# A change to a kernel

A Trainium2 kernel in raw Bass. Each change is traced through the code before it is run; then its result is given, and at the end why.

## The inputs

From the reference program:

~~~python
D_MODEL = 1024
BATCH = 1
SEQ = 512
DEPTH = 2
N_MIXERS = 2
N_A = (DEPTH + 1) // 2
N_B = DEPTH // 2
A_HEADS = 16
A_KV_HEADS = 4
A_GROUP = A_HEADS // A_KV_HEADS
A_HEAD_DIM = 64
A_QKV = A_HEADS * A_HEAD_DIM + 2 * A_KV_HEADS * A_HEAD_DIM
WINDOW = 128
BLK = 128
B_HEADS = 16
Q_LORA = 384
KV_LORA = 256
NOPE_DIM = 64
ROPE_DIM = 32
V_DIM = 64
B_IN = Q_LORA + KV_LORA + ROPE_DIM
ROPE_THETA = 10000.0
D_FF = int(math.ceil(8 * D_MODEL / 3 / 256) * 256)
EPS = 1e-6
NEG = -1e30
kernel_name = "hybrid_swa_sink_alibi_mla_swiglu_encoder"
_drawn_inputs = setup_inputs
def setup_inputs(seed: int = 0) -> dict:
    key = jax.random.key(seed)
    ks = jax.random.split(key, 20)
    def w(k, shape, fan_in):
        return jax.random.normal(k, shape, jnp.float32) * (fan_in ** -0.5)
    def gain(k, shape):
        return 1.0 + 0.02 * jax.random.normal(k, shape, jnp.float32)
    x = jax.random.normal(ks[0], (BATCH, SEQ, D_MODEL), jnp.float32)
    offset = jax.random.randint(ks[1], (BATCH, 1), 0, 1024, dtype=jnp.int32)
    positions = offset + jnp.arange(SEQ, dtype=jnp.int32)[None, :]
    return {
        "x": x,
        "positions": positions,
        "norm_mix": gain(ks[2], (DEPTH, D_MODEL)),
        "norm_ffn": gain(ks[3], (DEPTH, D_MODEL)),
        "a_w_qkv": w(ks[4], (N_A, D_MODEL, A_QKV), D_MODEL),
        "a_sink": 0.5 * jax.random.normal(ks[5], (N_A, A_HEADS), jnp.float32),
        "a_w_o": w(ks[6], (N_A, A_HEADS * A_HEAD_DIM, D_MODEL), A_HEADS * A_HEAD_DIM),
        "b_w_in": w(ks[7], (N_B, D_MODEL, B_IN), D_MODEL),
        "b_g_q": gain(ks[8], (N_B, Q_LORA)),
        "b_g_kv": gain(ks[9], (N_B, KV_LORA)),
        "b_w_uq": w(ks[10], (N_B, Q_LORA, B_HEADS * (NOPE_DIM + ROPE_DIM)), Q_LORA),
        "b_w_ukv": w(ks[11], (N_B, KV_LORA, B_HEADS * (NOPE_DIM + V_DIM)), KV_LORA),
        "b_w_o": w(ks[12], (N_B, B_HEADS * V_DIM, D_MODEL), B_HEADS * V_DIM),
        "ffn_w_gu": w(ks[13], (DEPTH, D_MODEL, 2 * D_FF), D_MODEL),
        "ffn_w_down": w(ks[14], (DEPTH, D_FF, D_MODEL), D_FF),
        "final_norm": gain(ks[15], (D_MODEL,)),
    }
def setup_inputs(seed=0):
    import zlib
    import numpy as np
    out = dict(_drawn_inputs(seed))
    spreads = {}
    factors = {'norm_mix': 5.948,
     'norm_ffn': 2.866,
     'a_sink': 5.193,
     'b_g_q': 8.0,
     'b_g_kv': 8.0,
     'final_norm': 2.86}
    for name, (base, spread) in spreads.items():
        noise = np.random.default_rng([zlib.crc32(name.encode()), seed]).standard_normal(out[name].shape)
        drawn = base * np.exp(spread * noise) if base else spread * noise
        out[name] = __import__('jax').numpy.asarray(drawn.astype(out[name].dtype))
    for name, factor in factors.items():
        out[name] = (out[name] * factor).astype(out[name].dtype)
    return out
~~~

## The kernel

This version passes the check below. Parts that the changes do not touch are left out, as marked.

~~~python
from contextlib import ExitStack
import numpy as np
import concourse.bass as bass
from concourse import mybir
F32 = mybir.dt.float32
F32R = mybir.dt.float32r
I32 = mybir.dt.int32
ALU = mybir.AluOpType
ACT = mybir.ActivationFunctionType
AX_X = mybir.AxisListType.X
P = 128
D = 1024
KD = D // P
T = 512
NT = T // P
HEADS = 16
GROUPS = 4
HG = HEADS // GROUPS
HD = 64
WINDOW = 128
QL, KVL, ROPE, NOPE = 384, 256, 32, 64
B_IN = QL + KVL + ROPE
QK = NOPE + ROPE
DFF = 2816
FB = DFF // P
HALF = FB // 2
EPS = 1e-6
MASKED = -1e36
SLOT = HALF * P
# ... lines 30 to 32 left out
C_HALF = 2 * HALF + KD
# ... lines 34 to 38 left out
W_COLS = KD * P
W_DOWN = HALF * P
W_LAT = 2 * B_IN
W_UQ = QL // P * HG * QK
# ... lines 43 to 75 left out
def build(nc, x, positions, norm_mix, norm_ffn, a_w_qkv, a_sink, a_w_o, b_w_in, b_g_q, b_g_kv,
          b_w_uq, b_w_ukv, b_w_o, ffn_w_gu, ffn_w_down, final_norm, out):
    ctx = ExitStack()
    with ctx:
# ... lines 80 to 141 left out
        f_hi, f_lo, gate_t, gate_s, hid = region(ot_start, [
            ("f_hi", [P, HALF, T], F32R), ("f_lo", [P, HALF, T], F32R),
# ... lines 144 to 148 left out
        bq_hi, bq_lo, bk_hi, bk_lo = region(x_start, [
            ("bq_hi", [P, HG, T], F32R), ("bq_lo", [P, HG, T], F32R),
            ("bk_hi", [P, HG, T], F32R), ("bk_lo", [P, HG, T], F32R)])
        cq_hi, cq_lo, ckv_hi, ckv_lo, q_n, bv_hi, bv_lo, s_b, bpt_hi, bpt_lo, rope_a = region(scratch, [
            ("cq_hi", [P, QL // P, T], F32R), ("cq_lo", [P, QL // P, T], F32R),
            ("ckv_hi", [P, KVL // P, T], F32R), ("ckv_lo", [P, KVL // P, T], F32R),
            ("q_n", [P, NT, HG * QK], F32),
# ... lines 156 to 159 left out
        krope_t = ss1
# ... lines 161 to 212 left out
        exp_ready = sem("exp_ready")
# ... lines 214 to 221 left out
        latn_ready = sem("latn_ready")
# ... lines 223 to 225 left out
        krope_pool = sem("krope_pool")
# ... lines 227 to 240 left out
        def raw_part(s, cols, kv):
            w = w_raw[s][:, 0:cols]
            return w if not kv else w.rearrange("p (b c d) -> p b c d", c=2, d=HD)
        def split_part(w, s, cols, kv):
            w = w[s][:, 0:cols]
# ... lines 246 to 253 left out
        U_DOWN0 = U_FFN0 + C_HALF + 2 * HALF
        U_DOWN1 = U_FFN1 + C_HALF + 2 * HALF
# ... lines 256 to 267 left out
        uq_v = b_w_uq[0].rearrange("(k p) (g n) -> p k g n", p=P, n=HG * QK)
# ... lines 269 to 271 left out
        def _(sp):
            def load(c2, s, src, cols):
                if not (isinstance(c2, int) and c2 == 0):
                    wait(sp, w_ready, 2 * c2 + s - 1)
                dst = w_raw[s][:, 0:src.shape[1] * cols].rearrange("p (k n) -> p k n", n=cols)
# ... lines 277 to 296 left out
            with sp.Fori(0, GROUPS) as g:
                for s in range(2):
                    load(C_Q // 2 + g, s, qkv_v[:, :, 2 * g + s, :], P)
            def load_wo(layer, c0):
                with sp.Fori(0, KD // 2) as i:
                    for s in range(2):
                        load(c0 // 2 + i, s, wo_v[layer][:, :, 2 * i + s, :], P)
            def load_ffn(layer, c0):
                for half in range(2):
                    c2 = c0 // 2 + half * C_HALF // 2
                    with sp.Fori(0, HALF) as j:
                        load(c2 + j, 0, gu_v[layer][:, :, half * HALF + j, :], P)
                        load(c2 + j, 1, gu_v[layer][:, :, FB + half * HALF + j, :], P)
                    with sp.Fori(0, KD // 2) as i:
                        for s in range(2):
                            load(c2 + HALF + i, s,
                                 down_v[layer][:, half * HALF:(half + 1) * HALF, 2 * i + s, :], P)
# ... lines 314 to 320 left out
            with sp.Fori(0, GROUPS) as g:
                load(C_B // 2 + g, 0, uq_v[:, :, g, :], HG * QK)
# ... lines 323 to 334 left out
        def _(pool):
            def w_split_hi(c2, s, cols, kv=False):
                wait(pool, w_in[s], 16 * c2 + 16)
                if not (isinstance(c2, int) and c2 == 0):
                    wait(pool, w_used, 2 * c2 + s - 1)
                pool.tensor_scalar(split_part(w_hi, s, cols, kv), raw_part(s, cols, kv), 1.0, 1.0, ALU.mult, ALU.mult) \
                    .then_inc(w_hi_ready, 1)
            def sum_squares(n, m, b, first=False):
                wait(pool, sq_ready, n.base + m + 1)
                if first:
# ... lines 345 to 357 left out
            w_split_hi(0, 0, W_COLS)
            w_split_hi(0, 1, W_COLS)
            sum_squares(norms[0], 0, 0, first=True)
# ... lines 361 to 364 left out
            with pool.Fori(1, KD // 2) as i:
# ... lines 366 to 372 left out
            w_split_hi(C_V // 2, 1, 4 * GROUPS * HD)
            w_split_hi(C_Q // 2, 0, W_COLS)
# ... lines 375 to 380 left out
                                   pattern=[[-1, nk * P]], channel_multiplier=1).then_inc(near_p, 1)
                pool.wait_ge(near_p, NT + 2 * qb + 1)
                pool.affine_select(out=view, in_=view, compare_op=ALU.is_ge, fill=MASKED, base=WINDOW + gap,
                                   pattern=[[1, nk * P]], channel_multiplier=-1).then_inc(near_p, 1)
            w_split_hi(C_Q // 2, 1, W_COLS)
            pool.wait_ge(near_p, 3 * NT)
            pool.wait_ge(pool_consts, 2 + HEADS)
            pool.wait_ge(vec_consts, 6)
            def a_group(g, last=False):
                wait(pool, s_free, S_A + 16 * g)
                pool.tensor_copy(par[:], par_all[:, g, :]).then_inc(par_ready, 1)
                wait(pool, par_ready, g + 1)
                wait(pool, pt_done, T_A + A_TG * g)
                for b in range(2):
                    pool.tensor_copy(s_a[:, b, :, 0:1], par[:, HG:2 * HG].unsqueeze(2)).then_inc(sinkcol_ready, 1)
                def make_bias(u):
                    nk = A_KB[u // HG][1]
                    if u >= 2:
                        wait(pool, s_free, S_A + 16 * g + u - 1)
                    pool.tensor_scalar(bias[:, u % 2, 0:nk * P], near[:, u // HG, 0:nk * P],
                                       par[:, u % HG:u % HG + 1], 1.0, ALU.mult, ALU.mult).then_inc(bias_ready, 1)
                make_bias(0)
                for u in range(16):
                    n, hd = u // HG, u % HG
                    nk = A_KB[n][1]
                    if u + 2 < 16 and u % 2 == 0:
                        make_bias(u + 2)
                    wait(pool, rsum_ready, 16 * g + u + 1)
                    view = s_a[:, n % 2, hd, 1:1 + nk * P]
                    pool.tensor_scalar(view, view, stat[:, 2, u % 8:u % 8 + 1], 1.0, ALU.mult, ALU.mult) \
                        .then_inc(p_ready, 1)
                    if u == 3:
                        w_split_hi(C_Q // 2 + 1 + g, 1, W_COLS)
                    if u == 12 and not last:
                        w_split_hi(C_Q // 2 + 2 + g, 0, W_COLS)
            w_split_hi(C_Q // 2 + 1, 0, W_COLS)
            with pool.Fori(0, GROUPS - 1) as g:
                a_group(g)
            a_group(GROUPS - 1, last=True)
            def wo_phase(n, c0):
                for s in range(2):
                    w_split_hi(c0 // 2 + 1, s, W_COLS)
                    sum_squares(n, s, s, first=s == 0)
                with pool.Fori(1, KD // 2) as i:
                    for s in range(2):
                        w_split_hi(c0 // 2 + 1 + i, s, W_COLS)
                        sum_squares(n, 2 * i + s, s)
# ... lines 428 to 443 stand in the diff
                    for s in range(2):
                        if cols:
                            w_split_hi(c2 + HALF + 1 + i, s, cols)
                        if n is not None:
                            sum_squares(n, 2 * i + s, s, first=first and s == 0)
                pair(0, W_DOWN, first=True)
                with pool.Fori(1, KD // 2 - 1) as i:
                    pair(i, W_DOWN)
                pair(KD // 2 - 1, next_cols)
            wo_phase(norms[1], C_WOA)
            ffn_half(0, 0, None, W_COLS)
            pool.wait_ge(pos_in, 16)
            for i in range(ROPE // 2):
                pool.memset(inv_f[:, i:i + 1], float(INV_FREQ[i])).then_inc(pool_consts, 1)
            ffn_half(0, 1, norms[2], W_LAT)
            w_split_hi(C_LAT // 2 + 1, 0, W_LAT)
            w_split_hi(C_LAT // 2 + 1, 1, W_LAT)
            w_split_hi(C_B // 2, 0, W_UQ)
            w_split_hi(C_B // 2, 1, W_UKV, kv=True)
            pool.wait_ge(lrs_step, LRS_KV)
            for t in range(NT):
                view = lat[:, t, QL:QL + KVL]
# ... lines 466 to 477 stand in the diff
                    view = s_b[:, u // 4 % 2, u % 4, :]
                    pool.tensor_scalar(view, view, stat[:, 2, u % 8:u % 8 + 1], 1.0, ALU.mult, ALU.mult) \
                        .then_inc(p_ready, 1)
                    if u == 3:
                        w_split_hi(C_B // 2 + 1 + g, 0, cols0)
                    if u == 7:
                        w_split_hi(C_B // 2 + 1 + g, 1, cols1, kv=cols0 == W_UQ)
            with pool.Fori(0, GROUPS - 1) as g:
                b_group(g, W_UQ, W_UKV)
            b_group(GROUPS - 1, W_COLS, W_COLS)
            wo_phase(norms[3], C_WOB)
            ffn_half(1, 0, None, W_COLS)
            ffn_half(1, 1, norms[4], 0)
        @block.scalar
        def _(act):
            def split_x(n, m, b, src=None):
                src = h[:, m, :] if src is None else src
                wait(act, n.block_sem, n.block_base + m + 1)
                if n.gain is not None:
                    act.activation(x_hi[:, m, :], src, ACT.Copy, scale=gains[:, n.gain, m, :]) \
                        .then_inc(x_hi_ready, 1)
                if n.number or not isinstance(m, int):
                    wait(act, ss_ready, n.base + m - 1)
                act.activation(n.sq[:, b, :], src, ACT.Square).then_inc(sq_ready, 1)
            def rms(n):
                act.wait_ge(ms_ready, n.number + 1)
                act.activation(ms_n[:, 1, :], ms_n[:, 0, :], ACT.Sqrt).then_inc(rms_n, 1)
            act.wait_ge(gain_in, 16)
            for s in range(2):
                split_x(norms[0], s, s)
            with act.Fori(1, KD // 2) as i:
                for s in range(2):
                    split_x(norms[0], 2 * i + s, s)
            rms(norms[0])
            act.wait_ge(w_used, C_V + 2)
            act.wait_ge(rs_n_ready, 1)
            for t in range(NT):
                act.activation(v_all[:, t, :], banks[t][:, 0:GROUPS * HD], ACT.Copy, scale=rs_n[:, 2 * t:2 * t + 1]) \
                    .then_inc(s_free, 16 // NT)
            def a_k_hi(g, first=False):
                if not first:
                    wait(act, s_done, 16 * g)
                for b in range(2):
                    act.activation(kp_hi[b * HD:(b + 1) * HD, b, :], k_dup[b * HD:(b + 1) * HD, g, :], ACT.Copy) \
                        .then_inc(kp_hi_ready, 1)
            v_by_group = v_all[:].rearrange("p t (g d) -> p t g d", g=GROUPS)
            def a_v_hi(g, first=False):
                if not first:
                    wait(act, o_done, 4 * g)
                act.activation(av_hi[:, :, HD:2 * HD], v_by_group[:, :, g, :], ACT.Copy).then_inc(v_hi_ready, 1)
            def a_q_hi(g, i, first=False):
                if not first:
# ... lines 530 to 534 left out
            a_k_hi(0, first=True)
            a_q_hi(0, 0, first=True)
            a_q_hi(0, 1, first=True)
            act.wait_ge(s_free, S_A)
            a_v_hi(0, first=True)
            def a_group(g, last):
                def expo(u):
                    n, hd = u // HG, u % HG
# ... lines 543 to 545 left out
                    view = s_a[:, n % 2, hd, 0:1 + A_KB[n][1] * P]
# ... lines 547 to 599 left out
            with act.Fori(0, GROUPS - 1) as g:
                a_group(g, False)
            a_group(GROUPS - 1, True)
            def wo_phase(n):
                with act.Fori(0, KD // 2) as i:
# ... lines 605 to 607 left out
            def ffn_half(layer, half, n):
                u0 = (U_FFN0, U_FFN1)[layer] + half * C_HALF
                j0 = (2 * layer + half) * HALF
                with act.Fori(0, HALF) as j:
# ... lines 612 to 615 left out
                if n is not None:
                    with act.Fori(0, KD // 2) as i:
# ... lines 618 to 633 left out
            def lat_squares(half):
                at, width = ((QL, KVL), (0, QL))[half]
                act.wait_ge((lat_kv_ready, lat_q_ready)[half], NT)
                for t in range(NT):
                    if half or t:
                        act.wait_ge(lsq_ready, half * NT + t)
                    col = t if half else NT + t
                    act.activation(lat_sq[:, 0:width], lat[:, t, at:at + width], ACT.Square, scale=width ** -0.5,
                                   accum_out=lat_stat[:, 0, col:col + 1]).then_inc(lsq_ready, 1)
            def b_pt_hi(unit, dst, scale):
                wait(act, pt_done, unit + 1)
                act.activation(dst, banks[3 + unit % 2][:], ACT.Copy, scale=scale).then_inc(pt_hi_ready, 1)
            b_pt_hi(T_BPRE, cq_hi[:, 0, :], g_q[:, 0:1])
            b_pt_hi(T_BPRE + 1, cq_hi[:, 1, :], g_q[:, 1:2])
            lat_squares(0)
            b_pt_hi(T_BPRE + 2, cq_hi[:, 2, :], g_q[:, 2:3])
            lat_squares(1)
            act.wait_ge(lrs_step, 2)
            act.activation(lat_stat[:, 1, :], lat_stat[:, 0, :], ACT.Sqrt).then_inc(lrms_ready, 1)
            def b_q_out(g, t):
                if t == 0 and not (isinstance(g, int) and g == 0):
                    wait(act, pt_done, T_B + B_TG * (g - 1))
                wait(act, proj_done, U_BG * g + t + 1)
                act.activation(q_n[:, t, :], banks[6 + t % 2][:, 0:HG * QK], ACT.Copy,
                               scale=q_scale[:, t:t + 1]).then_inc(proj_free, 1)
            def b_k_hi(g, i):
                wait(act, proj_done, U_BG * g + 4 + i + 1)
                for b in range(2):
                    act.activation(bk_hi[0:NOPE, 2 * i + b, :], banks[6 + i][b * HD:(b + 1) * HD, :], ACT.Copy) \
                        .then_inc(kp_hi_ready, 1)
            def b_q_hi(hd, base):
                wait(act, pt_done, base + hd + 1)
                act.activation(bq_hi[0:QK, hd, :], banks[3 + hd % 2][0:QK, :], ACT.Copy).then_inc(pt_hi_ready, 1)
            bv_hi_v = bv_hi[:].rearrange("p t a (s d) -> p (t a) s d", d=HD)
            def b_v_hi(g, i):
                wait(act, o_done, 4 * GROUPS + 2 * g)
                wait(act, proj_done, U_BG * g + 6 + i + 1)
                act.activation(bv_hi_v[:, 4 * i:4 * i + 4, ::2, :],
                               banks[6 + i][:].rearrange("p (t s d) -> p t s d", t=4, s=2), ACT.Copy) \
                    .then_inc(v_hi_ready, 1)
            act.wait_ge(lrs_step, LRS_Q)
            for t in range(3):
                b_q_out(0, t)
            for b in range(KVL // P):
                b_pt_hi(T_BPRE + 3 + b, ckv_hi[:, b, :], g_kv[:, b:b + 1])
            b_q_out(0, 3)
            act.wait_ge(pt_free, T_BPRE + 6)
            act.activation(bk_hi[NOPE:QK, 0, :], krope_t[NOPE:QK, :], ACT.Copy).then_inc(pt_hi_ready, 1)
            b_q_hi(0, T_BPRE + 6)
            act.activation(bk_hi[NOPE:QK, 1, :], krope_t[NOPE:QK, :], ACT.Copy).then_inc(krope_hi, 1)
            b_k_hi(0, 0)
            b_q_hi(1, T_BPRE + 6)
            b_q_hi(2, T_BPRE + 6)
# ... lines 687 to 692 stand in the diff
                    if u >= 8:
                        wait(act, pt_done, T_B + B_TG * g + 4 * (n - 1))
                    elif isinstance(g, int) and g == 0:
                        pass
                    else:
                        wait(act, pt_done, T_B + B_TG * g)
                    (wait if u else wait_on)(act, max_ready, 16 * g + u + 1)
                    act.activation(s_b[:, n % 2, u % 4, :], banks[u % 3][:], ACT.Exp, bias=stat[:, 0, u % 8:u % 8 + 1],
                                   accum_out=stat[:, 1, u % 8:u % 8 + 1]).then_inc(exp_ready, 1)
                def pt_hi(n, i):
                    wait(act, pt_done, T_B + B_TG * g + 4 * n + i + 1)
                    act.activation(bpt_hi[:, n % 2, i, :], banks[3 + i % 2][:], ACT.Copy).then_inc(pt_hi_ready, 1)
                def o_hi(pair):
                    wait(act, o_done, 4 * GROUPS + 2 * g + pair + 1)
                    act.activation(ot_hi[:, 2 * g + pair, :], banks[5][:], ACT.Copy).then_inc(o_hi_ready, 1)
                expo(0)
                expo(1)
                expo(2)
                expo(3)
                for n in range(HG):
                    if n < 3:
                        expo(4 * n + 4)
                        expo(4 * n + 5)
                        expo(4 * n + 6)
                        if n == 0:
                            expo(7)
                            b_v_hi(g, 0)
                        pt_hi(n, 0)
                        if n:
                            expo(4 * n + 7)
                        for i in range(1, 4):
                            if n == 0 and i == 2:
                                b_v_hi(g, 1)
                            if n == 2 and i < 3 and not last:
                                b_q_out(g + 1, i - 1)
                            pt_hi(n, i)
                        if n == 2:
                            o_hi(0)
                    else:
                        if not last:
                            b_q_out(g + 1, 2)
                            b_q_out(g + 1, 3)
                        for i in range(4):
                            pt_hi(n, i)
                            if i % 2 == 0 and not last:
                                b_k_hi(g + 1, i // 2)
                        if not last:
                            for hd in range(HG):
                                b_q_hi(hd, T_B + B_TG * g + 16)
                        o_hi(1)
            with act.Fori(0, GROUPS - 1) as g:
# ... lines 744 to 755 left out
        def _(pe):
# ... lines 757 to 760 left out
            def w_block(s, cols, k):
                return w_hi[s][:, k * cols:(k + 1) * cols], w_lo[s][:, k * cols:(k + 1) * cols]
            def project(c2, s, unit, unit_base, src_hi, src_lo, blocks=KD, ready=None):
                pe.wait_ge(w_ready, 2 * c2 + s + 1)
# ... lines 765 to 811 left out
            for s in range(2):
                pe.wait_ge(w_ready, C_V + s + 1)
                for t in range(NT):
# ... lines 815 to 818 left out
                    for k in range(4):
                        if s == 0:
                            cols = slice(k * GROUPS * HD, (k + 1) * GROUPS * HD)
                            wh, wl = v0_hi[:, cols], v0_lo[:, cols]
# ... lines 823 to 841 left out
            def a_group(g, last):
                def scores(u):
                    n, hd = u // HG, u % HG
# ... lines 845 to 847 left out
                    q = (slice(None), hd // 2, slice(n * P, (n + 1) * P))
                    k = (slice(None), hd % 2, slice(k0 * P, (k0 + nk) * P))
                    product(banks[u % 3][:, 0:nk * P], aq_hi[q], aq_lo[q], kp_hi[k], kp_lo[k], True, True) \
                        .then_inc(s_done, 1)
                def transposes(n, i):
                    unit = T_A + A_T0[n] + i
                    pe.wait_ge(pt_free, A_TG * g + unit - 1)
                    for j, hd in enumerate((0, 2, 1, 3)):
                        if i == 0:
                            pe.wait_ge(p_ready, 16 * g + 4 * n + (hd + 1 if j != 2 else 3))
                        last_ = pe.transpose(banks[3 + unit % 2][:, j * P:(j + 1) * P],
                                             s_a[:, n % 2, hd, 1 + i * P:1 + (i + 1) * P], ident[:])
# ... lines 860 to 918 left out
            with pe.Fori(0, GROUPS - 1) as g:
                a_group(g, False)
            a_group(GROUPS - 1, True)
            def wo_phase(c0, u0, o_count):
                pe.wait_ge(o_free, o_count)
                with pe.Fori(0, KD // 2) as i:
                    for s in range(2):
                        project(c0 // 2 + i, s, s, u0 + 2 * i, ot_hi, ot_lo)
            def ffn_half(layer, half, n, fin=None):
                c2 = ((C_FFN0, C_FFN1)[layer] + half * C_HALF) // 2
                u0 = (U_FFN0, U_FFN1)[layer] + half * C_HALF
                j0 = (2 * layer + half) * HALF
                if n is not None:
                    def part(c, bank, blocks):
                        if blocks[0] == 0:
                            pe.wait_ge(w_ready, 2 * c2 + c + 1)
# ... lines 935 to 950 left out
                else:
                    for j in range(2):
                        for s in range(2):
                            project(c2 + j, s, s, u0 + 2 * j, x_hi, x_lo)
                with pe.Fori(2, HALF) as j:
                    for s in range(2):
                        project(c2 + j, s, s, u0 + 2 * j, x_hi, x_lo)
                def down(i, s, first=False):
                    project(c2 + HALF + i, s, s, u0 + 2 * HALF + 2 * i, f_hi, f_lo, blocks=HALF,
                            ready=(lambda k: (f_ready, j0 + k + 1)) if first else None)
# ... lines 961 to 966 left out
                down(0, 0, first=True)
# ... lines 968 to 970 left out
                with pe.Fori(1, KD // 2) as i:
# ... lines 972 to 983 left out
            for c in range(4):
                pe.wait_ge(w_ready, C_LAT + c + 1)
                for t in range(NT):
# ... lines 987 to 991 left out
                    for kk in range(2):
# ... lines 993 to 997 left out
                        for half, (a, b) in enumerate(((0, QL), (QL, B_IN))):
                            last = product(banks[2 * t + half][:, 0:b - a], xh, xl, wh[:, a:b], wl[:, a:b],
# ... lines 1000 to 1013 left out
            def b_q(g, t):
# ... lines 1015 to 1017 left out
                for k in range(QL // P):
                    wh, wl = w_block(0, HG * QK, k)
                    ch, cl = cq_hi[:, k, t * P:(t + 1) * P], cq_lo[:, k, t * P:(t + 1) * P]
                    last = product(banks[6 + t % 2][:, 0:HG * QK], ch, cl, wh, wl, k == 0, k == QL // P - 1)
                last.then_inc(proj_done, 1)
            def b_k(g, i):
                if i == 0:
                    pe.wait_ge(w_ready, C_B + 2 * g + 2)
                pe.wait_ge(proj_free, U_B + U_BG * g + 4 + i - 1)
                for k in range(KVL // P):
                    wh, wl = (w[1][:, k * HG * HD + i * P:k * HG * HD + (i + 1) * P] for w in (w_hi, w_lo))
                    o = banks[6 + i][:]
                    first = pe.matmul(o, wl, ckv_hi[:, k, :], start=k == 0, stop=False)
                    if i == 0 and k == 0:
                        first.then_inc(w_used, 1)
                    pe.matmul(o, wh, ckv_lo[:, k, :], start=False, stop=False)
                    last = pe.matmul(o, wh, ckv_hi[:, k, :], start=False, stop=k == KVL // P - 1)
                last.then_inc(proj_done, 1)
            def b_v(g, i):
                pe.wait_ge(proj_free, U_B + U_BG * g + 6 + i - 1)
                for t in (2 * i, 2 * i + 1):
                    o = banks[6 + i][:, t % 2 * HG * HD:(t % 2 + 1) * HG * HD]
                    for k in range(KVL // P):
                        wh, wl = (w[1][:, W_UKV // 2 + k * HG * HD:W_UKV // 2 + (k + 1) * HG * HD]
                                  for w in (w_hi, w_lo))
                        ch, cl = ckv_hi[:, k, t * P:(t + 1) * P], ckv_lo[:, k, t * P:(t + 1) * P]
                        last = product(o, ch, cl, wh, wl, k == 0, k == KVL // P - 1)
                last.then_inc(proj_done, 1)
            def b_turn_q(g, base, hd):
                if hd == 0:
                    pe.wait_ge(rope_v, 8 * g + 12)
                pe.wait_ge(pt_free, base + hd - 1)
                for t in range(NT):
                    last = pe.transpose(banks[3 + hd % 2][0:QK, t * P:(t + 1) * P],
                                        q_n[:, t, hd * QK:(hd + 1) * QK], ident[:])
                last.then_inc(pt_done, 1)
            pe.wait_ge(pt_free, T_BPRE + 3)
            for t in range(3):
                b_q(0, t)
            pe.wait_ge(latn_ready, NT)
            lat_turn(3)
            lat_turn(4)
            b_q(0, 3)
            pe.wait_ge(rope_v, 4)
            pe.wait_ge(pt_free, T_BPRE + 4)
            for t in range(NT):
                last = pe.transpose(banks[4][0:ROPE, t * P:(t + 1) * P], lat[:, t, QL + KVL:B_IN], ident[:])
            last.then_inc(pt_done, 1)
            pe.wait_ge(pt_free, T_BPRE + 5)
            for i in range(2):
                b_k(0, i)
# ... lines 1069 to 1075 stand in the diff
                    if qb == 0:
# ... lines 1077 to 1082 stand in the diff
                    k = (slice(0, QK), n, slice(None))
                    product(banks[u % 3][:], bq_hi[q], bq_lo[q], bk_hi[k], bk_lo[k], True, True).then_inc(s_done, 1)
                def transposes(n, i):
                    pe.wait_ge(pt_free, T_B + B_TG * g + 4 * n + i - 1)
                    for qb in range(NT):
                        if i == 0:
                            pe.wait_ge(p_ready, 16 * (GROUPS + g) + 4 * n + qb + 1)
                        last_ = pe.transpose(banks[3 + i % 2][:, qb * P:(qb + 1) * P],
                                             s_b[:, n % 2, qb, i * P:(i + 1) * P], ident[:])
                        if n == 0 and i == 3 and qb == 0:
                            last_.then_inc(w_used, 1)
                    last_.then_inc(pt_done, 1)
                def values(n, i):
                    if i == 0:
                        pe.wait_ge(pt_free, T_B + B_TG * g + 4 * n + 4)
                        if n == 0:
                            pe.wait_ge(proj_free, U_B + U_BG * g + U_BG)
                    if i == 0 and n % 2 == 0:
                        pe.wait_ge(o_free, O_B + 2 * g + n // 2)
                    v = (slice(None), i, n // 2, slice(HD, HD + P) if n % 2 else slice(0, P))
                    p = (slice(None), n % 2, i, slice(None))
                    last_ = product(banks[5][:], bv_hi[v], bv_lo[v], bpt_hi[p], bpt_lo[p],
                                    n % 2 == 0 and i == 0, n % 2 == 1 and i == NT - 1)
                    if n % 2 and i == NT - 1:
                        last_.then_inc(o_done, 1)
                scores(0)
                scores(1)
                scores(2)
                scores(3)
                for n in range(HG):
                    if n < 3:
                        scores(4 * n + 4)
                        scores(4 * n + 5)
                        scores(4 * n + 6)
                        scores(4 * n + 7)
                        if n and not last:
                            b_q(g + 1, n - 1)
                        for i in range(NT):
                            if n == 0 and i % 2 == 0:
                                b_v(g, i // 2)
                            transposes(n, i)
                            if n:
                                values(n - 1, i)
                        if n == 2 and not last:
                            b_q(g + 1, 2)
                    else:
                        if not last:
                            b_q(g + 1, 3)
# ... lines 1131 to 1139 left out
            with pe.Fori(0, GROUPS - 1) as g:
# ... lines 1141 to 1146 left out
        def _(dve):
            def w_split_lo(c2, s, cols, kv=False):
                wait(dve, w_hi_ready, 2 * c2 + s + 1)
                dve.tensor_tensor(split_part(w_lo, s, cols, kv), raw_part(s, cols, kv), f(split_part(w_hi, s, cols, kv)),
                                  ALU.subtract) \
                    .then_inc(w_ready, 1)
            def w_half_lo(c2, s, cols, part, kv=False):
                if part == 0:
                    wait(dve, w_hi_ready, 2 * c2 + s + 1)
                    at = slice(0, cols // 2)
                else:
                    at = slice(cols // 2, cols)
                if kv:
                    raw = w_raw[s][:, 0:cols].rearrange("p (b c d) -> p b c d", c=2, d=HD)[:, :, part, :]
# ... lines 1161 to 1196 left out
            for m in range(KD):
# ... lines 1198 to 1200 left out
                if m < 2:
                    w_split_lo(0, m, W_COLS)
# ... lines 1203 to 1206 left out
            w_split_lo(C_V // 2, 1, 4 * GROUPS * HD)
            invert_n(norms[0])
            w_split_lo(C_Q // 2, 0, W_COLS)
# ... lines 1210 to 1232 left out
            w_split_lo(C_Q // 2, 1, W_COLS)
# ... lines 1234 to 1244 left out
            def a_q_out(g, i, first=False):
                wait(dve, w_used, C_Q + 2 * g + i + 1)
                if not (first and i == 0):
# ... lines 1248 to 1254 left out
            for i in range(2):
                a_q_out(0, i, first=True)
                a_q_lo(0, i)
                if i == 0:
                    w_split_lo(C_Q // 2 + 1, 0, W_COLS)
# ... lines 1260 to 1265 left out
            def a_group(g, last):
                def read_scores(u):
                    n, hd = u // HG, u % HG
# ... lines 1269 to 1276 left out
                    dve.tensor_tensor_reduce(s_a[:, n % 2, hd, 1:1 + w], bias[:, u % 2, 0:w], banks[u % 3][:, 0:w],
                                             -1.0, par[:, HG + hd:HG + hd + 1], ALU.add, ALU.min,
# ... lines 1279 to 1297 left out
                for n in range(NT):
                    u = 4 * n + 4
                    if n < 3:
# ... lines 1301 to 1305 left out
                        if n:
                            pt_lo(n - 1, 1)
                        if n > 1:
                            o_lo(n - 2)
                        inv(u)
                        read_scores(u + 2)
                        inv(u + 1)
                        if n and A_KB[n - 1][1] > 2:
                            pt_lo(n - 1, 2)
                        read_scores(u + 3)
                        if n == 0:
                            w_split_lo(C_Q // 2 + 1 + g, 1, W_COLS)
                        if n:
                            pt_lo(n, 0)
                        inv(u + 2)
                    else:
                        inv(u - 1)
                        pt_lo(2, 1)
                        if not last:
                            w_split_lo(C_Q // 2 + 2 + g, 0, W_COLS)
                        o_lo(1)
                        pt_lo(2, 2)
                        if not last:
                            a_q_out(g + 1, 0)
                            a_q_lo(g + 1, 0)
                            a_k_lo(g + 1)
                        pt_lo(3, 0)
                        o_lo(2)
                        pt_lo(3, 1)
                if not last:
                    a_q_out(g + 1, 1)
                    a_q_lo(g + 1, 1)
                o_lo(3)
                if not last:
                    a_v_lo(g + 1)
            with dve.Fori(0, GROUPS - 1) as g:
                a_group(g, False)
            a_group(GROUPS - 1, True)
            def add_to_h(c, bank_s, m, used, dst=None):
                wait(dve, w_used, used)
                dst = h[:, m, :] if dst is None else dst
                dve.tensor_tensor(dst, h[:, m, :], banks[6 + bank_s][:], ALU.add).then_inc(proj_free, 1)
            def wo_phase(n, c0):
                with dve.Fori(0, KD // 2) as i:
                    for s in range(2):
                        add_to_h(c0, s, 2 * i + s, c0 + 2 * i + s + 1)
                        w_split_lo(c0 // 2 + 1 + i, s, W_COLS)
                        split_x_lo(n, 2 * i + s)
# ... lines 1354 to 1361 stand in the diff
                        take_rs_t(norms[2 * layer + 1])
                    wait(dve, w_used, 2 * c2 + 2 * j + 1)
# ... lines 1364 to 1370 stand in the diff
                    if not (isinstance(j, int) and j0 + j == 0):
                        wait(dve, f_ready, j0 + j)
                    dve.tensor_tensor(hid[:], banks[1 if first else 7][:], gate_s[:], ALU.mult).then_inc(proj_free, 1)
# ... lines 1374 to 1380 stand in the diff
                    mid()
                def turned(m, s):
                    wait(dve, pt_done, T_FIN + m + 1)
                    dve.tensor_tensor(out_n_v[:, :, m, :], banks[3 + s][:].rearrange("p (t n) -> p t n", t=NT),
                                      g_fin[:, m, :].unsqueeze(1).to_broadcast([P, NT, P]), ALU.mult) \
                        .then_inc(pt_free, 1)
                final = n is not None and n.gain is None
                def pair(i, cols):
                    for s in range(2):
                        m = 2 * i + s
                        if final and not (isinstance(i, int) and i == 0):
                            wait(dve, pt_done, T_FIN + m - 1)
                            wait(dve, sq_ready, n.base + m - 1)
                        add_to_h(c2, s, m, 2 * c2 + 2 * HALF + m + 1, h_fin[:, s, :] if final else None)
                        if cols:
                            w_split_lo(c2 + HALF + 1 + i, s, cols)
                        if final:
                            if not (isinstance(i, int) and i == 0 and s == 0):
                                turned(m - 1, 1 - s)
                        elif n is not None:
                            split_x_lo(n, m)
                pair(0, W_DOWN)
                with dve.Fori(1, KD // 2 - 1) as i:
                    pair(i, W_DOWN)
                pair(KD // 2 - 1, next_cols)
                if final:
                    turned(KD - 1, 1)
            tab = [0]
            def step(ins):
                tab[0] += 1
                ins.then_inc(tab_v, 1)
                dve.wait_ge(tab_v, tab[0])
            def angles():
                dve.wait_ge(pool_consts, 2 + HEADS + ROPE // 2)
                step(dve.tensor_copy(pos_f[:], pos_r[:]))
                for t in range(NT):
                    step(dve.tensor_scalar(ang[:, t, :], inv_f[:], pos_f[:, t:t + 1], None, ALU.mult))
                step(dve.tensor_scalar(turns[:], ang[:], float(1.0 / (2.0 * np.pi)), None, ALU.mult))
                step(dve.tensor_scalar(turns[:], turns[:], ROUND, None, ALU.add))
                step(dve.tensor_scalar(turns[:], turns[:], ROUND, None, ALU.subtract))
                step(dve.tensor_scalar(turns_hi[:], turns[:], 1.0 / 2048.0, None, ALU.mult))
                step(dve.tensor_scalar(turns_hi[:], turns_hi[:], ROUND, None, ALU.add))
                step(dve.tensor_scalar(turns_hi[:], turns_hi[:], ROUND, 2048.0, ALU.subtract, ALU.mult))
                step(dve.tensor_tensor(turns[:], turns[:], turns_hi[:], ALU.subtract))
                for part in two_pi_parts():
                    step(dve.scalar_tensor_tensor(ang[:], turns_hi[:], -part, ang[:], ALU.mult, ALU.add))
                    step(dve.scalar_tensor_tensor(ang[:], turns[:], -part, ang[:], ALU.mult, ALU.add))
                step(dve.tensor_scalar(ang[:], ang[:], 3.1415925, -3.1415925, ALU.min, ALU.max))
# ... lines 1429 to 1438 left out
            ffn_half(0, 0, None, W_COLS)
# ... lines 1440 to 1443 left out
            w_split_lo(C_LAT // 2 + 1, 0, W_LAT)
            w_split_lo(C_LAT // 2 + 1, 1, W_LAT)
            w_split_lo(C_B // 2, 0, W_UQ)
# ... lines 1447 to 1482 left out
            lrs(dve.tensor_scalar(q_scale[:], lat_stat[:, 2, 0:NT], QK ** -0.5, None, ALU.mult))
            assert lat_steps[0] == LRS_Q
            w_split_lo(C_B // 2, 1, W_UKV, kv=True)
# ... lines 1486 to 1492 left out
            def b_rotate_q(g, half):
                wait(dve, proj_free, U_B + U_BG * g + 2 * half + 2)
                ts = slice(2 * half, 2 * half + 2)
                view = q_n[:].rearrange("p t (h d) -> p t h d", h=HG)[:, ts, :, NOPE:QK]
                shape = [P, 2, HG, ROPE]
                rotate(view, cos_n[:, ts, :].unsqueeze(2).to_broadcast(shape),
                       sin_n[:, ts, :].unsqueeze(2).to_broadcast(shape),
                       rope_a[:].rearrange("p (t h d) -> p t h d", t=NT, h=HG)[:, ts],
                       rope_b[:].rearrange("p (t h d) -> p t h d", t=NT, h=HG)[:, ts], 8 * g + 4 * half + 4)
            def b_k_lo(g, i):
                for b in range(2):
                    wait(dve, kp_hi_ready, 2 * GROUPS + 4 * g + 2 * i + b + 1)
                    ins = dve.tensor_tensor(bk_lo[0:NOPE, 2 * i + b, :], banks[6 + i][b * HD:(b + 1) * HD, :],
                                            f(bk_hi[0:NOPE, 2 * i + b, :]), ALU.subtract)
                    if b:
                        ins.then_inc(proj_free, 1)
            def b_q_lo(hd, base):
                wait(dve, pt_hi_ready, base - T_A + hd + 1)
                dve.tensor_tensor(bq_lo[0:QK, hd, :], banks[3 + hd % 2][0:QK, :], f(bq_hi[0:QK, hd, :]),
# ... lines 1512 to 1526 left out
            dve.tensor_copy(krope_t[NOPE:QK, :], banks[4][0:ROPE, :]).then_inc(pt_free, 1)
            def krope_lo(hd):
                dve.tensor_tensor(bk_lo[NOPE:QK, hd, :], krope_t[NOPE:QK, :], f(bk_hi[NOPE:QK, hd, :]), ALU.subtract) \
# ... lines 1530 to 1540 left out
            def b_group(g, last, cols0, cols1):
# ... lines 1542 to 1562 left out
                for n in range(HG):
# ... lines 1564 to 1593 left out
                    else:
# ... lines 1595 to 1600 left out
                        if not last:
                            for hd in range(HG):
                                b_q_lo(hd, T_B + B_TG * g + 16)
                                if hd == 0:
                                    b_k_lo(g + 1, 1)
                        o_lo(1)
            with dve.Fori(0, GROUPS - 1) as g:
                b_group(g, False, W_UQ, W_UKV)
            b_group(GROUPS - 1, True, W_COLS, W_COLS)
            wo_phase(norms[3], C_WOB)
            ffn_half(1, 0, None, W_COLS)
# ... lines 1612 to 1633 left out
~~~

## The check

Each version is built for the chip and then run in the instruction-level simulator with its race detector on. The run must end, and the outputs must be finite and agree with the reference within bounds. A version can fail by a data race, a semaphore race, a deadlock, NaN or inf, wrong values, a read of memory that it has not written, or a refusal by the build. The simulator fills memory that was never written with NaN and refuses most reads of bytes that still belong to an earlier tile. The race detector takes semaphore waits and drains, with what follows from them, as order. Queue order serves between TensorE's matmuls and transposes, except in the row-tile case below; on another engine it does not order a compute instruction's write after an earlier compute instruction's read, whatever the distance. It also counts as data races, when nothing orders them, two engines on one PSUM bank and 32-partition quadrant, reads included; two matmuls from different row tiles of one tiling mode into one bank and quadrant; and two Pool instructions in which different Q7 cores both read or both write the same 16 partitions, the cores being counted from each operand's start partition. A wait on an engine's compute instruction covers its earlier compute instructions. Most reads of SBUF or PSUM bytes last written under another tensor's name are refused, padding included.

## Change 1, to the kernel above

~~~diff
--- before.py
+++ after.py
@@ -428,16 +428,19 @@
             def ffn_half(layer, half, n, next_cols):
                 c2 = ((C_FFN0, C_FFN1)[layer] + half * C_HALF) // 2
                 j0 = (2 * layer + half) * HALF
-                def hidden(j, cols, first=False):
-                    w_split_hi(c2 + j + 1, 0, cols)
+                def hidden(j, cols, first=False, second=False):
+                    if not second:
+                        w_split_hi(c2 + j + 1, 0, cols)
                     if first:
                         w_split_hi(c2 + j + 1, 1, cols)
+                        w_split_hi(c2 + j + 2, 0, cols)
                     wait(pool, silu_ready, j0 + j + 1)
                     pool.tensor_tensor(gate_s[:], gate_s[:], rs_t[:], ALU.mult).then_inc(silu_rs_ready, 1)
                     if not first:
                         w_split_hi(c2 + j + 1, 1, cols)
                 hidden(0, W_COLS, first=half == 0)
-                with pool.Fori(1, HALF - 1) as j:
+                hidden(1, W_COLS, second=half == 0)
+                with pool.Fori(2, HALF - 1) as j:
                     hidden(j, W_COLS)
                 hidden(HALF - 1, W_DOWN)
                 def pair(i, cols, first=False):
@@ -466,12 +469,15 @@
                 pool.tensor_scalar(view, view, lat_stat[:, 2, NT + t:NT + t + 1], 1.0, ALU.mult, ALU.mult) \
                     .then_inc(latn_ready, 1)
             pool.wait_ge(pt_free, T_BPRE + 6)
+            pool.wait_ge(latn_ready, NT)
             for hd in (2, 3):
-                pool.tensor_copy(bk_hi[NOPE:QK, hd, :], krope_t[NOPE:QK, :]).then_inc(krope_pool, 1)
+                pool.tensor_scalar(bk_hi[NOPE:QK, hd, :], krope_t[NOPE:QK, :], 1.0, 1.0, ALU.mult, ALU.mult) \
+                    .then_inc(krope_pool, 1)
             for hd in (2, 3):
                 pool.wait_ge(krope_pool, hd - 1)
                 pool.tensor_tensor(bk_lo[NOPE:QK, hd, :], krope_t[NOPE:QK, :], f(bk_hi[NOPE:QK, hd, :]),
                                    ALU.subtract).then_inc(krope_pool, 1)
+            pool.wait_ge(krope_pool, 4)
             def b_group(g, cols0, cols1):
                 for u in range(16):
                     wait(pool, rsum_ready, 16 * (GROUPS + g) + u + 1)
@@ -687,6 +693,7 @@
             b_k_hi(0, 1)
             b_q_hi(3, T_BPRE + 6)
             act.wait_ge(vec_consts, 8)
+            act.wait_ge(krope_pool, 4)
             def b_group(g, last):
                 def expo(u):
                     n = u // 4
@@ -1069,7 +1076,6 @@
                 for hd in (2 * i, 2 * i + 1):
                     b_turn_q(0, T_BPRE + 6, hd)
             pe.wait_ge(krope_ready, 2)
-            pe.wait_ge(krope_pool, 4)
             def b_group(g, last):
                 def scores(u):
                     n, qb = u // 4, u % 4
@@ -1077,6 +1083,8 @@
                         pe.wait_ge(pt_free, T_B + B_TG * g - HG + n + 1)
                         if n % 2 == 0:
                             pe.wait_ge(proj_free, U_B + U_BG * g + 5 + n // 2)
+                        if n == 2:
+                            pe.wait_ge(krope_pool, 4)
                     before = 16 * g + (u - 2 if u >= 3 else (0, -2, -1)[u])
                     pe.wait_ge(exp_ready, S_B - S_A + before)
                     q = (slice(0, QK), n, slice(qb * P, (qb + 1) * P))
@@ -1354,8 +1362,9 @@
             def ffn_half(layer, half, n, next_cols, mid=None):
                 c2 = ((C_FFN0, C_FFN1)[layer] + half * C_HALF) // 2
                 j0 = (2 * layer + half) * HALF
-                def hidden(j, cols, first=False):
-                    w_split_lo(c2 + j + 1, 0, cols)
+                def hidden(j, cols, first=False, second=False):
+                    if not second:
+                        w_split_lo(c2 + j + 1, 0, cols)
                     if first:
                         invert_n(norms[2 * layer + 1])
                         w_split_lo(c2 + j + 1, 1, cols)
@@ -1364,7 +1373,9 @@
                     if not (isinstance(j, int) and j0 + j == 0):
                         wait(dve, silu_ready, j0 + j)
                     dve.tensor_tensor(gate_t[:], banks[0 if first else 6][:], rs_t[:], ALU.mult).then_inc(proj_free, 1)
-                    if not first:
+                    if first:
+                        w_split_lo(c2 + j + 2, 0, cols)
+                    else:
                         w_split_lo(c2 + j + 1, 1, cols)
                     wait(dve, w_used, 2 * c2 + 2 * j + 2)
                     wait(dve, silu_rs_ready, j0 + j + 1)
@@ -1374,7 +1385,8 @@
                     wait(dve, f_hi_ready, j0 + j + 1)
                     dve.tensor_tensor(f_lo[:, j, :], hid[:], f(f_hi[:, j, :]), ALU.subtract).then_inc(f_ready, 1)
                 hidden(0, W_COLS, first=half == 0)
-                with dve.Fori(1, HALF - 1) as j:
+                hidden(1, W_COLS, second=half == 0)
+                with dve.Fori(2, HALF - 1) as j:
                     hidden(j, W_COLS)
                 hidden(HALF - 1, W_DOWN)
                 if mid is not None:
~~~

### Trace

1. Hunks in order.
 - Pool `ffn_half`: `hidden` gains `second`. The `first` trip also splits `(c2+2, 0)`, trip 1 is unrolled, and the loop is now `Fori(2, HALF - 1)`. Touches `w_hi[0]`, `w_raw[0]`, `w_hi_ready`, `w_in`, `w_used`.
 - Pool krope: wait on `latn_ready`, copies become `tensor_scalar`, then a wait for `krope_pool` 4. Touches `bk_hi`/`bk_lo[64:96, 2:4]`, `krope_t`.
 - ACT: wait for `krope_pool` 4 before `b_group`.
 - PE: the same wait leaves the front of `b_group` and appears in `scores` at `n == 2`, `qb == 0`.
 - DVE `ffn_half`: `second`, with `w_split_lo(c2 + j + 2, 0, cols)` after the gate multiply in the first trip. Trip 1 is unrolled.

2. Order of splits on Pool, half 0. Trip 0 issues (c2+1,0), (c2+1,1), (c2+2,0). Trip 1 skips s=0 and issues (c2+2,1). Trip 2 issues (c2+3,0), (c2+3,1). Trip 9 is the last in the loop, and trip 10 (`HALF-1`) takes (c2+11, both) with `W_DOWN`. Unit numbers 2c2+2, +3, +4, +5, +6 stay ascending, each incrementing `w_hi_ready` once. With half 1, `first` and `second` are both false, so trips 0 and 1 are the old body. The pieces skipped and added match one for one. `cols` is `W_COLS` for both, since unit (c2+2,0) was formerly split by `hidden(1, W_COLS)`.

3. Order on DVE. Trip 0: (c2+1,0), `invert_n`, (c2+1,1), gate multiply, (c2+2,0). Trip 1: no s=0, gate multiply, then (c2+2,1) through the `else`. `w_ready` therefore also ascends 2c2+3, +4, +5, +6. The old `if not first` became `if first ... else`, so every later trip still does (c2+j+1,1). Counts agree with Pool.

4. Is `w_hi[0]` overwritten while unit (c2+1,0) is still read? The third Pool split waits `w_used >= 2*(c2+2)+0-1 = 2c2+3`. `add_to_h` waits `c0+2i+s+1` before reading the bank of that unit, so `w_used` counts finished units; 2c2+3 means unit 2c2+2, exactly (c2+1,0), is finished. PE started that unit only after `w_ready >= 2c2+3`, so DVE's earlier reads of `w_hi[0]` and write of `w_lo[0]` are ordered before too. DVE's new write of `w_lo[0]` waits `w_hi_ready >= 2c2+5`, and that increment sits behind Pool's wait. The chain PE to Pool to DVE closes it.

5. Is the raw weight there? Pool waits `w_in[0] >= 16*(c2+2)+16`. SP's `load(c2+2, 0)` waits `w_ready >= 2c2+3`, given by DVE's (c2+1,0), first in trip 0. The load before it on the SP queue, (c2+1,1), waits `w_ready >= 2c2+2`. Neither needs anything after the new position.

6. Can the earlier split form a cycle? Pool now sits on `w_used >= 2c2+3` before `silu_ready >= j0+1`. Unit 2c2+2 needs `w_ready 2c2+3`, already given, and a free bank. Lines 935 to 950 of PE are left out, so its bank wait is not shown. The j=0 pair uses banks 0 and 1 (`banks[0 if first else 6]`, `banks[1 if first else 7]`) and j=1 uses 6 and 7. Bank 6 was last read by `wo_phase`'s final even block, which is before `hidden`. Even with `project`'s usual form as at `b_k` (unit minus one), the value would be u0+1, which the gate multiply supplies, and DVE issues that before its new split. Only the second multiply, u0+2, lies behind the new split, and that would be the wait of unit 2c2+3, which the third split does not need. Unit 2c2+1 needs nothing later. On the DVE side: gate multiply, wait for Pool's third split, wait for `silu_rs_ready`. Pool: third split, `silu_ready` (ACT, from the gate multiply), product. Every arrow points backwards in issue order.

7. Unit 2c2+3 may wait for the second multiply; does trip 0 need it? No: Pool's (c2+2,1) in trip 1 wants `w_used >= 2c2+4`, after trip 0's product on Pool and after DVE's `hid` multiply in trip 0. DVE's (c2+2,1) follows the trip 1 gate multiply, as before. Trip 10 and `pair` see the same state as earlier.

8. Unrolled trip 1 with an int `j`. `isinstance(j, int) and j0 + j == 0` is false since j0+1 is at least 1, so the `f_ready` and `silu_ready` waits are kept: DVE waits `silu_ready >= j0+1` before rewriting `gate_t`. `wait` already receives plain ints from trip 0. The banks are 6 and 7 because `first` is false.

9. Pool krope instructions. The input `krope_t[64:96]` is written by DVE `tensor_copy`, which increments `pt_free`, and Pool waits `T_BPRE + 6`. It is read under the same name. The new `tensor_scalar(..., 1.0, 1.0, ALU.mult, ALU.mult)` has the form `w_split_hi` uses to write F32R; both operands are SBUF, start at partition 64 and have 32 rows. Multiplying by one keeps the value and `bk_lo` takes the remainder from what was actually stored, so values hold.

10. Pool core overlap. The krope operands start at 64, so the check counts their rows from another core than instructions starting at 0. Neighbours before: the `lat` scalings, all partitions. `pool.wait_ge(latn_ready, NT)` waits for the fourth increment, the last of them, and covers the earlier splits as well. The four increments precede it on Pool, so it cannot hang. Neighbours after: `b_group`'s scaling of `s_b`, starting at 0. With PE's front wait gone, `rsum_ready` for u=0 alone would no longer imply the krope work through PE. `pool.wait_ge(krope_pool, 4)` restores the order directly: two `tensor_scalar` plus two `tensor_tensor` make 4. The waits for 1 and 2 in the subtract loop still follow the first two increments, queue FIFO.

11. PE's moved wait. Reads of `bk_hi`/`bk_lo` use index `n` as head. Units u=0..7 read heads 0 and 1, whose rope rows come from ACT and DVE, with `pe.wait_ge(krope_ready, 2)` kept. Head 2 is first read by u=8, `qb == 0`, `n == 2`: the wait fires. Head 3 at u=12 follows on the same engine. For groups 1 to 3 the value remains 4 and nothing else shown increments it, so the wait passes. Pool reaches 4 without needing scores, so PE cannot be caught.

12. Who else leaned on PE's old wait? Writers in `b_group` that might reuse `krope_t` (`ss1`) or `bk` bytes later. ACT now waits for 4 before `expo(0)`, so every exponential, and everything DVE, Pool and PE do after it, follows Pool's krope work. What runs ahead is PE's first scores into banks 0 to 2, and DVE's reductions from them into `stat`. Pool's krope work touches neither. DVE's lines 1542 to 1562 are left out, so any other early DVE write is not visible. `b_k_hi` for g+1 writes rows 0:64 of `bk_hi`, apart from 64:96. ACT's wait closes no ring: Pool needs `pt_free T_BPRE + 6`, which ACT already waited for earlier.

13. Weighing. The unit counters stay in sequence, slot reuse is guarded, and Pool's differing core map is fenced on both sides. The riskiest access is Pool's early write of `w_hi[0]` for (c2+2,0), closed by `wait(pool, w_used, 2 * c2 + s - 1)`; next is PE's head 2 read, closed by `pe.wait_ge(krope_pool, 4)` at `n == 2`. Remaining doubt lies in the unseen PE first-pair lines and the early DVE lines of `b_group`. The forecast is that the version passes.

Verdict before the run: it passes the check (chance of passing: 88 in 100).

### Result

The version passed the check.

## Why change 1 passed

A near version failed with a data race:

~~~text
RaceCondition: Single-core race (core 0)
WRITE(s_b_126) without proper synchronization with prior op READ(ss1_111) which is Pool instruction #299, but this WRITE is only synchronized with Pool instructions through #295.
Prior Instruction I-1216 :  PL TensorTensor wait:S[krope_pool]>=2 out=[dt.float32r@bk_lo_118_set+132608:[[2048, 32], [1, 512]]] in=[dt.float32@ss1_111_set+32768:[[512, 32], [1, 512]], dt.float32@bk_hi_117_set+132608:[[2048, 32], [1, 512]]] op=AluOpType.subtract  update:S[krope_pool]++1
[cut]
~~~

From that version to this one:

~~~diff
--- before.py
+++ after.py
@@ -694,4 +694,5 @@
             b_q_hi(3, T_BPRE + 6)
             act.wait_ge(vec_consts, 8)
+            act.wait_ge(krope_pool, 4)
             def b_group(g, last):
                 def expo(u):
~~~

The weak place is the early exponentials of `b_group`. They write `s_b`, and the near version's message shows that a write of `s_b` touches bytes that Pool's `krope_t` (`krope_t = ss1`) still needs. It does not show which part of `s_b` is meant.

In the passing kernel, PE's `pe.wait_ge(krope_pool, 4)` stood before `b_group`. Every score, and through `max_ready` every `expo`, therefore followed Pool's four krope instructions. The DVE lines of that link are left out. Change 1 moves PE's wait to `n == 2`, so the scores of heads 0 and 1 can run while Pool still works.

ACT's new `act.wait_ge(krope_pool, 4)` restores the order before `expo(0)`.

The near version lacks only that line. Its message names the prior read: the Pool subtract with `wait:S[krope_pool]>=2`, the one for `hd` 3, reading `ss1_111`. It is Pool #299, while the write was ordered only through #295. The cut message does not name the writer; it is likely ACT's Exp in `expo`.

The rule comes from the check and the message: a write over bytes that another engine reads needs a semaphore path from that read. The Trainium skill's architecture overview agrees that engines run in parallel and synchronize only through semaphores.

On a chip. No chip run of this version is shown, and a pass in the simulator leaves that open.

The trace in hindsight. The forecast was right. Step 12 decided it: it asked who else leaned on PE's old wait, named `krope_t` (`ss1`), and closed it with ACT's wait for 4 before `expo(0)`. It did not say that the bytes at stake are those of `s_b`, and step 13 then ranked `w_hi[0]` and PE's head 2 read above this access. Step 6 rested on left-out PE lines and assumed `project`'s bank wait; step 12 left the early DVE lines open. The pass settles both doubts for the simulator only.

To carry over. When a wait before a loop is moved later on one engine, list the other engines whose first writes were ordered through it. Check whether those writes land on bytes that the awaited instructions still read under another tensor's name.
